# A change to a kernel

A Trainium2 kernel in Tile. Each change is traced through the code before it is run; then its result is given, and at the end why.

## The inputs

From the reference program:

~~~python
D_MODEL = 1024
BATCH = 1
SEQ = 512
DEPTH = 1
DN_HEADS = 8
DN_HEAD_DIM = 128
DN_WIDTH = DN_HEADS * DN_HEAD_DIM
CONV_K = 5
CHUNK = 64
MLA_HEADS = 8
Q_LORA = 512
KV_LORA = 256
NOPE_DIM = 128
ROPE_DIM = 64
V_DIM = 128
QK_DIM = NOPE_DIM + ROPE_DIM
MLA_WIDTH = MLA_HEADS * V_DIM
ROPE_THETA = 10000.0
Q_BLOCK = 128
N_EXPERTS = 16
CAPACITY_FACTOR = 2
D_EXPERT = 1024
N_BRANCHES = 2
N_MOD = 6
EPS = 1e-6
IN_SPLITS = (3 * DN_WIDTH,
             DN_WIDTH,
             2 * DN_HEADS,
             2 * DN_HEADS,
             Q_LORA,
             KV_LORA,
             ROPE_DIM,
             N_BRANCHES * D_MODEL)
N_IN = sum(IN_SPLITS)
kernel_name = 'hybrid_gdn_mla_ec_block'
~~~

The reference program's inputs, by name, type and shape:

~~~text
x: float32 [1, 512, 1024]
c: float32 [1, 1024]
positions: int32 [1, 512]
w_mod: float32 [1, 1024, 6144]
b_mod: float32 [1, 6144]
g_mix: float32 [1, 1024]
w_in: float32 [1, 1024, 7008]
conv_w: float32 [1, 5, 3072]
a_log: float32 [1, 2, 8]
dt_bias: float32 [1, 2, 8]
dn_o_gain: float32 [1, 128]
q_gain: float32 [1, 512]
w_uq: float32 [1, 512, 1536]
kv_gain: float32 [1, 256]
w_ukv: float32 [1, 256, 2048]
w_o_dn: float32 [1, 1024, 1024]
w_o_mla: float32 [1, 1024, 1024]
w_out: float32 [1, 1024, 1024]
g_ffn: float32 [1, 1024]
w_router: float32 [1, 1024, 16]
w_gate: float32 [1, 16, 1024, 1024]
w_up: float32 [1, 16, 1024, 1024]
w_down: float32 [1, 16, 1024, 1024]
g_final: float32 [1024]
~~~

## The kernel

This version passes the check below. Parts that the changes do not touch are left out, as marked.

~~~python
from contextlib import ExitStack
import numpy as np
import concourse.bass as bass
import concourse.tile as tile
from concourse import mybir
from concourse._compat import with_exitstack
F32 = mybir.dt.float32
F32R = mybir.dt.float32r
BF16 = mybir.dt.bfloat16
I32 = mybir.dt.int32
AF = mybir.ActivationFunctionType
OP = mybir.AluOpType
AX = mybir.AxisListType
PSUM = bass.MemoryType.PSUM
DRAM = bass.MemoryType.DRAM
EPS = 1e-6
S = 512
D = 1024
NE = 16
CAP = 64
COL_Z = 3072
COL_B = 4096
COL_CQ = 4128
COL_CKV = 4640
COL_KR = 4896
COL_G = 4960
INV_FREQ = [float.fromhex(s) for s in (
# ... lines 28 to 33 left out
def block_kernel(ctx: ExitStack, tc: tile.TileContext, x, c, positions, w_mod, b_mod, g_mix, w_in, conv_w,
# ... lines 35 to 38 left out
    def tap(name, ap):
        if dbg is not None and name in dbg:
            sp.dma_start(dbg[name], ap)
    regions = []
    def close_all():
        for r in reversed(regions):
            r.close()
    ctx.callback(close_all)
    class Region:
        def __init__(self, name, side="right", space=None, bufs=1):
            kw = {} if space is None else {"space": space}
            if space is None:
                kw["side"] = side
            regions.append(self)
            self.stack = ExitStack()
            self.pool = self.stack.enter_context(tc.tile_pool(name=name, bufs=bufs, reuse_waits="tile", **kw))
        def __call__(self, name, n=512, dt=F32, bufs=1, tag=None, p=128):
            shape = [p] + (list(n) if isinstance(n, (list, tuple)) else [n])
            return self.pool.tile(shape, dt, name=name, bufs=bufs, tag=tag or name)
        def close(self):
            self.stack.close()
# ... lines 60 to 62 left out
    dram = ctx.enter_context(tc.tile_pool(name="scratch", bufs=1, space=DRAM))
    pmm = Region("pmm", space=PSUM)
    def bank(name, bufs=2, reg=None):
        return (reg or pmm)(name if reg else "mm", 512, bufs=bufs)
    def mm(o, lhsT, rhs, start=True, stop=True):
        return pe.matmul(o, lhsT, rhs, start=start, stop=stop)
    def mm3(o, lh, ll, rh, rl, start, stop):
        mm(o, lh, rh, start, False)
        mm(o, lh, rl, False, False)
        mm(o, ll, rh, False, stop)
    def sub(eng, o, a, b):
        eng.tensor_tensor(o, a, b, op=OP.subtract)
    def split(hi, lo, src, eng=None):
        act.activation(hi, src, AF.Copy)
        sub(eng or dve, lo, src, hi.bitcast(F32))
# ... lines 78 to 81 left out
    sil32 = cmx("sil32", [8, 32])
    dve.tensor_copy(sil32, sil_c[:, :, None].to_broadcast([128, 8, 32]))
    jp = cmx("jp", 128, I32)
    pool.iota(jp, pattern=[[1, 128]], base=0, channel_multiplier=-1)
    ident = cst("ident", 128)
    dve.tensor_scalar(ident, jp, 0.0, None, op0=OP.is_equal)
# ... lines 88 to 94 left out
    iot = cst("iot", 64)
    pool.iota(iot, pattern=[[1, 64]], base=1, channel_multiplier=0, allow_small_or_imprecise_dtypes=True)
    rc = cmx("rc", 4)
    vec = cmx("vec", 128)
    vecT = cmx("vecT", 128)
    mod_d = dram.tile([1, 6144], F32, name="mod_d")
    W_BUFS = 4
    lo_eng, lo_n = [0], [3]
    def wload(W, c0, n, kt, kh, by=sp):
        Wr = W.rearrange("(k p) n -> p k n", p=128)
        res = []
        for i in range(0, kt, kh):
            v = wst("wraw", 1024, bufs=W_BUFS)[:, :kh * n].rearrange("p (k n) -> p k n", k=kh)
            by.dma_start(v, Wr[:, i:i + kh, c0:c0 + n])
            res.append(v)
        return res
    def lo_engine():
        lo_eng[0] += 1
        return dve if lo_eng[0] % lo_n[0] == 0 else pool
    def wsplit(raws, n=128, c=0, eng=None):
        hi, lo = wst("wh", 1024, F32R, bufs=2), wst("wl", 1024, F32R, bufs=2)
        kh = raws[0].shape[1]
        kt = kh * len(raws)
        hv = hi[:, :kt * n].rearrange("p (k n) -> p k n", k=kt)
        lv = lo[:, :kt * n].rearrange("p (k n) -> p k n", k=kt)
        eng = eng or lo_engine()
        for i, r in enumerate(raws):
            q = slice(i * kh, (i + 1) * kh)
            split(hv[:, q], lv[:, q], r[:, :, c:c + n], eng)
        return hv, lv
    def acc8(ps, hi, lo, rh, rl, kt=8):
        for k in range(kt):
            mm3(ps, hi[:, k], lo[:, k], rh(k), rl(k), k == 0, k == kt - 1)
# ... lines 128 to 131 left out
    def proj_tiles(cols, W=None, rh=h_hi, rl=h_lo, by=(sp,), to=bank):
        W = w_in[0] if W is None else W
        i = 0
        for c0 in cols:
            raws = wload(W, c0, 256, 8, 4, by[0])
            for s in range(2):
                hi, lo = wsplit(raws, 128, 128 * s)
                ps = to(("pja", "pjb")[i % 2])
                acc8(ps, hi, lo, rh, rl)
                yield i, ps
                i += 1
    def mod_pieces(bb, reg, preg, wbuf):
        ps_m = bank("mod", 1, preg)
        bm = reg("bm", 512)
        for g in range(4):
            act.dma_start(bm[32 * g:32 * g + 32], b_mod[:, (bb * 4 + g) * 512:(bb * 4 + g + 1) * 512].to_broadcast([32, 512]))
        wr = w_mod[0].rearrange("(p j) n -> p j n", j=8)
        for j in range(8):
            for u in range(2):
                w = wbuf()
                sp.dma_start(w, wr[:, j, bb * 2048 + u * 1024:bb * 2048 + u * 1024 + 1024])
                for v in range(2):
                    g = 2 * u + v
                    mm(ps_m[32 * g:32 * g + 32, :], sil32[:, j, :], w[:, 512 * v:512 * v + 512], j == 0, j == 7)
                yield
        dve.tensor_tensor(bm, ps_m, bm, op=OP.add)
        if bb:
            for g in range(4):
                act.dma_start(mod_d[:, (bb * 4 + g) * 512:(bb * 4 + g + 1) * 512], bm[32 * g:32 * g + 1])
        yield bm
    p0 = Region("p0", space=PSUM)
    lat = [bank(f"lat{i}", 1, p0) for i in range(5)]
# ... lines 164 to 189 left out
    for j in range(8):
        p = bank("mm")
        for t in range(4):
            pe.transpose(p[:, 128 * t:128 * (t + 1)], xt[t][:, 128 * j:128 * (j + 1)], ident)
        xT.append(pre(f"xT{j}", 512))
        (dve.tensor_copy if j % 2 else act.copy)(xT[j], p)
    ABc = cmx("ABc", 16)
# ... lines 197 to 225 left out
    def lat_raw(hf, i):
        raw = wst("wraw", 1024, bufs=W_BUFS).rearrange("p (k n) -> p k n", k=4)
        c0 = lat_cols[i]
        sp.dma_start(raw, w_in[0].rearrange("(k p) n -> p k n", p=128)[:, 4 * hf:4 * hf + 4, c0:c0 + 256])
        return raw
    def lat_half(hf, i, raw):
        hi, lo = wsplit([raw], 256, eng=pool if hf == 0 and i != 1 else dve)
        for l, r in ((hi, h_hi), (hi, h_lo), (lo, h_hi)):
            for s in range(2):
                for k in range(4):
                    j, c = 4 * hf + k, slice(128 * s, 128 * s + 128)
                    mm(lat[2 * i + s], l[:, k, c], r(j), j == 0 and l is hi and r is h_hi, j == 7 and l is lo)
    mod_half(0)
    raws = [lat_raw(0, i) for i in range(3)]
    mod_half(1)
    lat.append(bank("lat5", 1, p0))
    pre.close()
    attn_d = dram.tile([8, 128, 512], F32, name="attn_d")
    mp = Region("mla")
    def tmp(name, tag, dt=F32, bufs=2):
        return mp(name, 512, dt, bufs, tag)
    def hl(name, n):
        t = [mp(f"{name}{i}", 1024, F32R) for i in range(n)]
        return [v[:, :512] for v in t], [v[:, 512:] for v in t]
    SC = 192.0 ** -0.5
# ... lines 251 to 254 left out
    fv = mp("ckvf", [4, 512], tag="pt", bufs=2)
    sqk = [tmp("sq", "t0") for _ in range(2)]
    for i in range(2):
        act.activation(sqk[i], lat[i], AF.Square)
# ... lines 259 to 274 left out
        ps = lat[2 + i]
# ... lines 276 to 307 left out
    MAGIC = 12582912.0
    C1, C2 = 6.28125, 0.0019350051879882812
    C3 = 2.0 * np.pi - C1 - C2
    PI = 3.1415925
# ... lines 312 to 328 left out
    def early(name, first):
        return bank("pT", 3, pm) if first else bank(name)
    def rope(ps, first):
        xh, xl, xs = tmp("rx", "t0", F32R), tmp("rl", "t2", F32R, 1), tmp("xs", "t3", F32, 1)
        split(xh, xl, ps)
        pp = early("rope", first)
        mm(pp, perm, xh, True, False)
        mm(pp, perm, xl, False, True)
        dve.tensor_tensor(xs, ps, cosT, op=OP.mult)
        r = tmp("rr", "t1")
        dve.tensor_tensor(r, pp, sinT, op=OP.mult)
        dve.tensor_tensor(r, r, xs, op=OP.add)
        return r
    kr = rope(kr_ps, True)
    tap("kr", kr)
    KH, KL = mp("KH", 512, F32R), mp("KL", 512, F32R)
# ... lines 345 to 395 left out
        ps = bank("qn")
# ... lines 397 to 399 left out
        ps = early("kn", h < 2)
# ... lines 401 to 405 left out
    def stage_b(h):
        qn, kn = st_["qk", h]
        QS = st_["QS", h]
# ... lines 409 to 422 left out
    def stage_c(h):
# ... lines 424 to 426 left out
        def turn(k):
            ps = bank("pT", 3, pm)
            for t in range(4):
                pe.transpose(ps[:, 128 * t:128 * t + 128], pt_[:, t, 128 * k:128 * k + 128], ident)
            pTh, pTl = tmp("pTh", "pTh", F32R), tmp("pTl", "pTl", F32R)
            split(pTh, pTl, ps)
            return pTh, pTl
        ahead = [turn(0)]
        for k in range(4):
            if k < 3:
                ahead.append(turn(k + 1))
            pTh, pTl = ahead[k]
            o = 128 * (h % 4)
# ... lines 440 to 457 left out
    def chunked(v):
        return v.rearrange("p (c n) -> p c n", n=64)
    def permuted(o, i, put):
        ic = chunked(i)
        put(o[:, :, 0], ic[:, 0:4])
        put(o[:, ::-1, 1], ic[:, 4:8])
    halves = lambda v: v.rearrange("p (t c n) -> p t c n", t=4, c=2)
    beta, nbeta, gu, negc, bt = [cmx(n, [2, 4, 8]) for n in ("beta", "nbeta", "gu", "negc", "bt")]
    E = cmx("E", [2, 4, 4, 8])
    ssq_q, ssq_k = cmx("ssq_q", [4, 8]), cmx("ssq_k", [4, 8])
    o_reg = Region("o_reg", "left")
    o_acc = [o_reg(f"o{t}", [8, 128]) for t in range(4)]
    fill = Region("fill", "left")
    kq_d = dram.tile([4, 128, 2048], F32, name="kq_d")
    tok_d = dram.tile([2, 4, 128, 1024], F32, name="tok_d")
    int_d = dram.tile([2, 4, 128, 512], F32, name="int_d")
    nd_d = [dram.tile([128, 1024], F32, name=f"nd{g}") for g in range(2)]
    td_d = [dram.tile([128, 1024], F32, name=f"td{g}") for g in range(2)]
    tt_d = [dram.tile([128, 1024], F32, name=f"tt{g}") for g in range(2)]
    def hview(d, e, h):
        return d[e].rearrange("t p (h n) -> p t h n", h=8)[:, :, h, :]
# ... lines 479 to 482 left out
    dp = Region("prep")
    pp_ = Region("pprep", space=PSUM)
    Mbd, Lbd, Mpk, Spk = [], [], [], []
    for ty in range(2):
        m, l, mk, sk = dp(f"Mbd{ty}", 128), dp(f"Lbd{ty}", 128), dp(f"Mpk{ty}", 64), dp(f"Spk{ty}", 64)
        dve.memset(m, 0.0)
        dve.memset(l, 0.0)
        for cc in range(2):
            q = slice(64 * cc, 64 * cc + 64)
            fwd = cc == ty
            j = jp[q, q]
            dve.tensor_scalar(m[q, q], j, 0.0, None, op0=OP.is_ge if fwd else OP.is_le)
            dve.tensor_scalar(l[q, q], j, 0.0, None, op0=OP.is_lt if fwd else OP.is_gt)
            dve.tensor_scalar(mk[q], j, 0.0, None, op0=OP.is_ge if fwd else OP.is_le)
            dve.tensor_scalar(sk[q], j, 0.0, None, op0=OP.is_gt if fwd else OP.is_lt)
        Mbd.append(m)
        Lbd.append(l)
        Mpk.append(mk)
        Spk.append(sk)
    Ohalf = dp("Ohalf", [2, 128])
    dve.memset(Ohalf, 0.0)
    for cc in range(2):
        dve.memset(Ohalf[64 * cc:64 * cc + 64, cc, :], 1.0)
    def decays():
        al = dp("al", [2, 16])
        for i, v in enumerate((a_log, dt_bias)):
            pool.dma_start(al[:, i, :], bass.AP(tensor=v.tensor, offset=v.offset, ap=[[0, 128], [1, 16]]))
        raw = wload(w_in[0], COL_B, 32, 8, 8)
        bh, bl = wsplit(raw, 32)
        ps = bank("ba")
        acc8(ps[:32], bh, bl, h_hi, h_lo)
        baT = dp("baT", 512, p=32, tag="gM", bufs=2)
        permuted(halves(baT), ps[:32], dve.tensor_copy)
        ps = bank("tok", 1, pp_)
        for t in range(4):
            pe.transpose(ps[:, 32 * t:32 * t + 32], baT[:, 128 * t:128 * t + 128], ident[:32, :32])
        ba = dp("ba", [4, 32])
        dve.tensor_copy(ba, ps[:, :128].rearrange("p (t n) -> p t n", t=4))
        sg = dp("sg", [4, 16])
        act.activation(sg, ba[:, :, 0:16], AF.Sigmoid)
        t_ = [dp(f"sp{i}", [4, 16]) for i in range(5)]
        bc = lambda v: v[:, None, :].to_broadcast([128, 4, 16])
        dve.tensor_tensor(t_[0], ba[:, :, 16:32], bc(al[:, 1, :]), op=OP.add)
        dve.tensor_scalar(t_[1], t_[0], 0.0, None, op0=OP.max)
        dve.tensor_scalar(t_[2], t_[0], 0.0, None, op0=OP.min)
        dve.scalar_tensor_tensor(t_[2], t_[1], -1.0, t_[2], op0=OP.mult, op1=OP.add)
        act.activation(t_[2], t_[2], AF.Exp)
        act.activation(al[:, 0, :], al[:, 0, :], AF.Exp)
        dve.tensor_scalar(t_[3], t_[2], 2.0, None, op0=OP.add)
        dve.reciprocal(t_[3], t_[3])
        dve.tensor_tensor(t_[2], t_[2], t_[3], op=OP.mult)
        dve.tensor_tensor(t_[3], t_[2], t_[2], op=OP.mult)
        dve.tensor_scalar(t_[4], t_[3], 1.0 / 17, 1.0 / 15, op0=OP.mult, op1=OP.add)
        for n in (13, 11, 9, 7, 5, 3, 1):
            dve.tensor_tensor(t_[4], t_[4], t_[3], op=OP.mult)
            dve.tensor_scalar(t_[4], t_[4], 1.0 / n, None, op0=OP.add)
        dve.tensor_tensor(t_[4], t_[4], t_[2], op=OP.mult)
        dve.scalar_tensor_tensor(t_[4], t_[4], 2.0, t_[1], op0=OP.mult, op1=OP.add)
        dve.scalar_tensor_tensor(t_[4], t_[4], -1.0, bc(al[:, 0, :]), op0=OP.mult, op1=OP.mult)
        for ty in range(2):
            for cc in range(2):
                q = slice(64 * cc, 64 * cc + 64)
                d = ty ^ cc
                dve.tensor_copy(beta[q, ty], sg[q, :, 8 * d:8 * d + 8])
                dve.tensor_copy(gu[q, ty], t_[4][q, :, 8 * d:8 * d + 8])
        ps = bank("tok", 1, pp_)
        for ty in range(2):
            for i, w in enumerate((Mbd[ty], Lbd[ty], Ohalf[:, 0, :], Ohalf[:, 1, :])):
                mm(ps[:, 128 * ty + 32 * i:128 * ty + 32 * i + 32], w, gu[:, ty].rearrange("p t h -> p (t h)"))
        act.activation(E.rearrange("p y k t h -> p (y k t h)"), ps[:, :256], AF.Exp)
        dve.tensor_scalar(negc, E[:, :, 0], -1.0, None, op0=OP.mult)
    wm = Region("wm")
    mod_g = mod_pieces(1, wm, pp_, lambda: wm("wm", 1024, bufs=2))
    z_d = dram.tile([8, 128, 512], F32, name="z_d")
    sg_d = dram.tile([16, 128, 512], F32, name="sg_d")
    fill_q = [sp]
    def filler():
        for c0, n, fn, dst in ((COL_Z, 1024, AF.Silu, z_d), (COL_G, 2048, AF.Sigmoid, sg_d)):
            for i, ps in proj_tiles(range(c0, c0 + n, 256), by=fill_q):
                zz = fill("zz", 512, bufs=2)
                act.activation(zz, ps, fn)
                act.dma_start(dst[i], zz)
                yield
    fill_g = filler()
    kq = [dp(f"kq{h}", [4, 4, 64]) for h in range(8)]
    kf, qf = [v[:, :, 0:4:3] for v in kq], [v[:, :, 1:3] for v in kq]
    def conv(ps, ft, sl):
        cv = dp("cv", 512, bufs=2)
        w = lambda d: vecT[:, 24 * d + ft:24 * d + ft + 1]
        act.activation(cv, ps, AF.Copy, scale=w(2))
        for d in (0, 1, 3, 4):
            s = d - 2
            if s < 0:
                dve.scalar_tensor_tensor(cv[:, -s:], ps[:, :512 + s], w(d), cv[:, -s:], op0=OP.mult, op1=OP.add)
            else:
                dve.scalar_tensor_tensor(cv[:, :512 - s], ps[:, s:], w(d), cv[:, :512 - s], op0=OP.mult, op1=OP.add)
        permuted(sl, cv, lambda o, i: act.activation(o, i, AF.Silu))
    def to_tok(src, e, h, scale=None):
        ps = bank("tok", 1, pp_)
        for t in range(4):
            pe.transpose(ps[:, 128 * t:128 * t + 128], src[:, 128 * t:128 * t + 128], ident)
        tk = dp("tk", 512, bufs=2)
        if scale is None:
            act.activation(tk, ps, AF.Copy)
        else:
            for t in range(4):
                act.activation(tk[:, 128 * t:128 * t + 128], ps[:, 128 * t:128 * t + 128], AF.Copy, scale=scale[:, t:t + 1])
        act.dma_start(hview(tok_d, e, h), tk.rearrange("p (t n) -> p t n", t=4))
        tap(f"tok{e}_{h}", tk)
    for e, base, feat in ((0, 8, kf), (1, 0, qf)):
        for h, ps in proj_tiles(range(128 * base, 128 * base + 1024, 256)):
            f = feat[h]
            if e == 0:
                kc = dp("kc", 512, bufs=1)
                f = halves(kc)
            conv(ps, base + h, f)
            if e == 0:
                pool.tensor_copy(feat[h], f)
            for _ in range(2):
                next(mod_g, None)
            sq = dp("sq", 512, bufs=4)
            act.activation(halves(sq), f, AF.Square)
            if h % 4 == 0:
                sqs = []
            sqs.append(sq)
            if e:
                sp.dma_start(kq_d.rearrange("t p (h n) -> p t h n", h=8)[:, :, h, :], kq[h].rearrange("p t s n -> p t (s n)"))
            if e == 0:
                to_tok(kc, 0, h)
                if h == 5:
                    decays()
            if h % 4 < 3:
                continue
            ss = bank("pja", 1, pp_)
            for i in range(4):
                mm(ss[32 * i:32 * i + 32, :], ones[:, :32], sqs[i])
            rn = dp("rn", 512)
            act.activation(rn, ss, AF.Copy)
            ps = bank("tok", 1, pp_)
            for t in range(4):
                pe.transpose(ps[:, 128 * t:128 * t + 128], rn[:, 128 * t:128 * t + 128], ident)
            dve.tensor_copy((ssq_q if e else ssq_k)[:, :, h - 3:h + 1], ps.rearrange("p (t h n) -> p t h n", t=4, h=4)[:, :, :, 0])
        if e == 0:
            rk2 = dp("rk2", [4, 8])
            dve.tensor_scalar(ssq_k, ssq_k, EPS, None, op0=OP.add)
            dve.reciprocal(rk2, ssq_k)
            act.activation(ssq_k, ssq_k, AF.Sqrt)
            for ty in range(2):
                dve.tensor_tensor(beta[:, ty], beta[:, ty], rk2, op=OP.mult)
            dve.tensor_scalar(nbeta, beta, -1.0, None, op0=OP.mult)
            dve.tensor_tensor(bt, beta, E[:, :, 1], op=OP.mult)
    b64 = lambda v: v[:, :, None].to_broadcast([128, 8, 64])
    bh8 = lambda v: v[:, None, :].to_broadcast([128, 8, 64])
    h8 = lambda v: v.rearrange("p (h n) -> p h n", h=8)
    def blocks(ty):
        for d in range(2):
            cc = d ^ ty
            for b in range(2):
                for th in range(2):
                    yield 64 * d + 32 * b + 16 * th, 64 * cc + 32 * b, th, 32 * b
    lanes_ap = lambda td, l0, n=16: td[l0:l0 + n, :].rearrange("l (j i) -> j l i", j=32)
    FT, FV = 0, 1
    for t in range(4):
        Dt = []
        for ty in range(2):
            gM = dp("gM", 512, bufs=2)
            pool.tensor_tensor(h8(gM), bh8(Mpk[ty]), b64(gu[:, ty, t]), op=OP.mult)
            psd = bank("pjb", 1, pp_)
            mm(psd, Lbd[ty], gM)
            Dx, Di = dp("Dx", 512, bufs=4), dp("Di", 512, bufs=4)
            act.activation(Dx, psd, AF.Exp)
            pool.tensor_tensor(h8(Di), h8(Dx), bh8(Mpk[ty]), op=OP.mult)
            dve.tensor_tensor(h8(Dx), h8(Dx), bh8(Spk[ty]), op=OP.mult)
            dve.tensor_tensor(h8(Dx), h8(Dx), b64(nbeta[:, ty, t]), op=OP.mult)
            Dt.append((Dx, Di))
        tt = slice(128 * t, 128 * t + 128)
        for g in range(2):
            pv = bank("gkq", 2, pp_).rearrange("p (h e n) -> p h e n", h=4, e=2)
            hs = slice(4 * g, 4 * g + 4)
            for h in range(4):
                for cc in range(2):
                    q = slice(64 * cc, 64 * cc + 64)
                    mm(pv[q, h], kf[4 * g + h][:, t, cc], kq[4 * g + h][:, t, 2 * cc:2 * cc + 2][:, ::1 - 2 * cc])
            for e in range(2):
                for ty in range(2):
                    D_ = h8(Dt[ty][e])
                    dst = nAv(ty, t) if e == 0 else D_
                    dve.tensor_tensor(dst[:, hs], pv[:, :, e], D_[:, hs], op=OP.mult)
        for ty in range(2):
            act.dma_start(int_d[ty, t], Dt[ty][1])
        for _ in range(FT):
            next(fill_g)
    def inverses(ty):
        nl, pr, T = lan("nl", 1024), lan("pr", 1024), lan("lanT", 1024)
        for l0, r0, th, c0 in blocks(ty):
            sp.dma_start(lanes_ap(nd_d[ty], l0),
                         nA[ty][th][r0:r0 + 32].rearrange("p (th n) -> p th n", n=64)[:, :, c0:c0 + 32])
        sp.dma_start(pr, nd_d[ty])
        dve.tensor_copy(nl[0:64], pr[0:64])
        dve.tensor_copy(nl[64:128], pr[64:128][:, ::-1])
        pool.memset(T, 0.0)
        pool.memset(T[:, 0:1024:33], 1.0)
        sq3 = lambda v: v.rearrange("p (a b) -> p a b", a=32)
        T3, n3 = sq3(T), sq3(nl)
        for i in range(1, 32):
            pv = pr[:, :i * i].rearrange("p (a b) -> p a b", a=i)
            nb = n3[:, 0:i, i][:, None, :].to_broadcast([128, i, i])
            dve.tensor_tensor(pv, T3[:, 0:i, 0:i], nb, op=OP.mult)
            dve.tensor_reduce(T3[:, 0:i, i], pv, axis=AX.X, op=OP.add)
        To, Tt = pr, nl
        dve.tensor_copy(To[0:64], T[0:64])
        dve.tensor_copy(To[64:128], T[64:128][:, ::-1])
        dve.tensor_copy(sq3(Tt)[0:64], T3[0:64].rearrange("p a b -> p b a"))
        dve.tensor_copy(sq3(Tt)[64:128], T3[64:128].rearrange("p a b -> p b a")[:, ::-1, ::-1])
        sp.dma_start(td_d[ty], To)
        sp.dma_start(tt_d[ty], Tt)
    inverses(0)
    lo_n[0] = 6
    for h, ps in proj_tiles(range(2048, 3072, 256), to=lambda n: bank(n, 1, pp_)):
        sl = dp("sq", 512, bufs=4)
        for _ in range(0):
            next(mod_g, None)
        conv(ps, 16 + h, halves(sl))
        to_tok(sl, 1, h, ssq_k[:, :, h])
        for _ in range(FV):
            next(fill_g)
    pp_.close()
    wm.close()
    dp.close()
    if stop <= 1.5:
        return
    fill_q[0], lo_n[0] = act, 2
    dp = Region("steps")
    ps_ = Region("psteps", space=PSUM)
    Sst = dp("Sst", [8, 2, 128])
    h8 = lambda v: v.rearrange("p (h n) -> p h n", h=8)
    v4 = lambda v: v.rearrange("p (h n) -> p h n", h=4)
    W = {}
    def level(s):
        ty, t = (0, s) if s < 4 else (1, 7 - s)
        corner = []
        for cc in range(2):
            b = 0 if cc == ty else 1
            corner.append((64 * cc + 32 * b, 64 * cc + 32 * (1 - b), 32 * (1 - b)))
        if s in (0, 4):
            W["TtC"] = dp("TtC", [4, 8, 32])
            for d in range(2):
                for b in range(2):
                    l0, r0 = 64 * d + 32 * b, 64 * (d ^ ty) + 32 * b
                    sp.dma_start(W["TtC"][r0:r0 + 32].rearrange("p t h n -> p (t h) n"), lanes_ap(tt_d[ty], l0, 32))
            for n, k in (("Tbd", 2), ("ibd", 2), ("Mb", 1), ("Qb", 1)):
                W[n] = []
                for i in range(k):
                    z = dp(n, 1024, bufs=k)
                    pool.memset(z, 0.0)
                    W[n].append(h8(z))
        Tbd, ibd, Mb, Qb, TtC = W["Tbd"][s % 2], W["ibd"][s % 2], W["Mb"][0], W["Qb"][0], W["TtC"]
        kq_ = dp("kq", [8, 2, 128]) if s else None
        ktok = dp("ktok", [8, 128], bufs=2)
        vtok = dp("vtok", [8, 128], bufs=2)
        for d in range(2):
            for b in range(2):
                l0, r0 = 64 * d + 32 * b + 8 * t, 64 * (d ^ ty) + 32 * b
                q = slice(r0, r0 + 32)
                sp.dma_start(Tbd[q, :, q], lanes_ap(td_d[ty], l0, 8))
        sp.dma_start(vtok, h8(tok_d[1, t]))
        if s:
            sp.dma_start(kq_, kq_d[t].rearrange("p (h c n) -> p h c n", h=8, c=2))
        sp.dma_start(ktok, h8(tok_d[0, t]))
        for cc in range(2):
            q = slice(64 * cc, 64 * cc + 64)
            sp.dma_start(ibd[q, :, q], h8(int_d[ty, t])[q])
        for rs_, rd, cl in corner:
            pool.tensor_copy(Mb[rs_:rs_ + 32, :, rd:rd + 32], nAv(ty, t)[rs_:rs_ + 32, :, cl:cl + 32])
        ev = lambda v, o: v.rearrange("p (a o) n -> p o a n", o=2)[:, o]
        def corners(lhs, rhs, row, put):
            ps = bank("I", 1, ps_)[:, :128].rearrange("p (a n) -> p a n", a=4)
            rows = [row(c) for c in corner]
            place = rows, [r for r in (0, 32, 64, 96) if r not in rows]
            for a in range(4):
                for o in range(2):
                    for c, r in zip(corner, place[o]):
                        mm(ps[r:r + 32, a], lhs(2 * a + o, c), rhs(2 * a + o, c))
            for o in range(2):
                for c, r in zip(corner, place[o]):
                    act.activation(put(c, o), ps[r:r + 32], AF.Copy)
        corners(lambda h, c: Mb[:, h, c[1]:c[1] + 32], lambda h, c: TtC[:, t, h, :], lambda c: c[1],
                lambda c, o: ev(Qb, o)[c[1]:c[1] + 32, :, c[0]:c[0] + 32])
        corners(lambda h, c: Qb[:, h, c[0]:c[0] + 32], lambda h, c: Tbd[:, h, c[1]:c[1] + 32], lambda c: c[0],
                lambda c, o: ev(Tbd, o)[c[0]:c[0] + 32, :, c[1]:c[1] + 32])
        return ty, t, kq_, ktok, vtok, Tbd, ibd
    def step(s, L):
        ty, t, kq_, ktok, vtok, Tbd, ibd = L
        dirs = (ty, 1 - ty)
        col = lambda v, h: v[:, ty, t, h:h + 1]
        Qs = {}
        if s:
            for g in range(2):
                pK, pQ = [v4(bank(n, 1, ps_)) for n in "YQ"]
                Qs[g] = o_acc[t][:, 4 * g:4 * g + 4, :] if s < 4 else dp("Qs", [4, 128], bufs=2)
                for e, o in enumerate((pK, pQ)):
                    for h in range(4):
                        for cc in range(2):
                            c = 64 * (e ^ cc)
                            mm(o[64 * cc:64 * cc + 64, h, :], kq_[:, 4 * g + h, cc, c:c + 64], Sst[:, 4 * g + h, dirs[cc], :])
                for h in range(4):
                    hd = 4 * g + h
                    dve.scalar_tensor_tensor(vtok[:, hd, :], pK[:, h, :], col(negc, hd), vtok[:, hd, :], op0=OP.mult, op1=OP.add)
                for h in range(4):
                    act.activation(Qs[g][:, h, :], pQ[:, h, :], AF.Copy, scale=col(E[:, :, 0], 4 * g + h))
        if 0 < s < 7:
            dec = E[:, ty, 2:4, t, :].rearrange("p d h -> p h d")[:, :, ::1 - 2 * ty]
            for h in range(0, 8, 4):
                pool.tensor_tensor(Sst[:, h:h + 4], Sst[:, h:h + 4], dec[:, h:h + 4, :, None].to_broadcast([128, 4, 2, 128]), op=OP.mult)
        vns = []
        for g in range(2):
            hs = slice(4 * g, 4 * g + 4)
            pV = v4(bank("V", 1, ps_))
            for h in range(4):
                mm(pV[:, h, :], Tbd[:, 4 * g + h, :], vtok[:, 4 * g + h, :])
            if s < 7:
                v_ = vtok[:, hs, :]
                dve.tensor_tensor(v_, pV, bt[:, ty, t, hs][:, :, None].to_broadcast([128, 4, 128]), op=OP.mult)
            vn = dp("vn", [4, 128], bufs=2)
            for h in range(4):
                act.activation(vn[:, h, :], pV[:, h, :], AF.Copy, scale=col(beta, 4 * g + h))
            vns.append(vn)
        for g in range(2):
            if s < 7:
                pS = [v4(bank("S", 2, ps_)) for _ in range(2)]
                for h in range(4):
                    for cc in range(2):
                        q = slice(64 * cc, 64 * cc + 64)
                        mm(pS[cc][:, h, :], ktok[q, 4 * g + h, :], vtok[q, 4 * g + h, :])
                for cc in range(2):
                    o = Sst[:, 4 * g:4 * g + 4, dirs[cc], :]
                    if s == 0:
                        act.activation(o, pS[cc], AF.Copy)
                    else:
                        dve.tensor_tensor(o, o, pS[cc], op=OP.add)
        for g in range(2):
            pI = v4(bank("I", 1, ps_))
            for h in range(4):
                mm(pI[:, h, :], ibd[:, 4 * g + h, :], vns[g][:, h, :])
            oo = o_acc[t][:, 4 * g:4 * g + 4, :]
            if s == 0:
                act.activation(oo, pI, AF.Copy)
            elif s < 4:
                dve.tensor_tensor(oo, pI, oo, op=OP.add)
            else:
                dve.tensor_tensor(Qs[g], pI, Qs[g], op=OP.add)
                pool.tensor_tensor(oo, oo, Qs[g], op=OP.add)
    L = level(0)
    for s in range(8):
        if s == 2:
            inverses(1)
        Ln = level(s + 1) if s < 7 else None
        step(s, L)
        L = Ln
    for t in range(4):
        tap(f"o{t}", o_acc[t])
    for _ in fill_g:
        pass
    ps_.close()
    dp.close()
    lan.close()
    nAr.close()
    hTr.close()
    fill.close()
    if stop <= 2:
        return
    NB, NO = 17, 10
    exw = [Region(f"exw{b}") for b in range(3)]
    EQ = {}
    def ring(n, w, dt=F32):
        return exw[n % NB]("exw", 2048, dt)[:, :w]
    last = [(0, 256), (256, 256), (512, 256), (768, 128), (896, 128)]
    def order():
        q = [(m, 0, k) for k in range(4) for m in range(2)]
        for e in range(1, NE - 1):
            q += [(m, e - (m == 2), k) for m in (0, 2, 1) for k in range(4)]
        q += [(m, NE - 1, k) for m in range(2) for k in range(4)]
        return q + [(2, NE - 2, k) for k in range(4)] + [(2, NE - 1, k) for k in range(len(last))]
    parts = order()
    def load_quarters(n0, n1):
        for n in range(n0, n1):
            m, e, k = parts[n]
            W = (w_gate, w_up, w_down)[m][0, e].rearrange("(p j) n -> p j n", j=8)
            src = W[:, :, last[k][0]:sum(last[k])] if m == 2 and e == NE - 1 else W[:, 2 * k:2 * k + 2]
            EQ[parts[n]] = ring(n, src.shape[1] * src.shape[2]).rearrange("p (j n) -> p j n", j=src.shape[1])
            sp.dma_start(EQ[parts[n]], src)
    def quarter(*part):
        if part not in EQ:
            n = parts.index(part)
            load_quarters(n, n + 1)
        return EQ.pop(part)
    x1r = Region("x1r")
    xa = x1r("xa", [4, 1024])
    x1_tile = lambda t, name: xa[:, t]
    rt = Region("route")
    mgr = Region("mgr")
    ymr = Region("ymr")
    dp = Region("mix")
    px = Region("pmix", space=PSUM)
    def hl8(reg, name):
        return [reg(f"{name}{j}", 1024, F32R) for j in range(8)]
    def tmp(name, bufs=2):
        return dp(name, 512, bufs=bufs)
    am = hl8(mgr, "am")
    for j in range(8):
        a_ = tmp("a_", 3)
        sp.dma_start(a_, attn_d[j])
        split(am[j][:, :512], am[j][:, 512:], a_)
    ssq = dp("ssq", [4, 8])
    for t in range(4):
        for h in range(8):
            sq = dp("sqo", 128, bufs=2)
            if t:
                dve.scalar_tensor_tensor(sq, o_acc[t][:, h, :], 1.0, o_acc[t][:, h, :], op0=OP.mult, op1=OP.mult, accum_out=ssq[:, t, h:h + 1])
            else:
                act.activation(sq, o_acc[t][:, h, :], AF.Square, accum_out=ssq[:, t, h:h + 1])
    dve.tensor_scalar(ssq, ssq, 1.0 / 128, EPS * EPS * 128, op0=OP.mult, op1=OP.add)
    dve.scalar_tensor_tensor(ssq, ssq_q, EPS * 128, ssq, op0=OP.mult, op1=OP.add)
    act.activation(ssq, ssq, AF.Sqrt)
    dve.reciprocal(ssq, ssq)
    for t in range(4):
        dve.tensor_tensor(o_acc[t], o_acc[t], ssq[:, t, :][:, :, None].to_broadcast([128, 8, 128]), op=OP.mult)
    oz = []
    for h in range(8):
        ps = bank("oT", 2, px)
        for t in range(4):
            pe.transpose(ps[:, 128 * t:128 * t + 128], o_acc[t][:, h, :], ident)
        zz = tmp("zo")
        oz.append(dp(f"oz{h}", 1024, F32R))
        sp.dma_start(zz, z_d[h])
        pc, zc = chunked(ps), chunked(zz)
        for a, b in ((pc[:, 0:8:2], zc[:, 0:4]), (pc[:, 1:8:2][:, ::-1], zc[:, 4:8])):
            dve.scalar_tensor_tensor(b, a, vecT[:, 126:127], b, op0=OP.mult, op1=OP.mult)
        split(oz[h][:, :512], oz[h][:, 512:], zz)
        tap(f"oz{h}", zz)
    o_reg.close()
    def mod_last():
        acc = [x1_tile(2 + i, f"macc{i}") for i in range(2)]
        wr = w_mod[0].rearrange("(p j) n -> p j n", j=8)
        for i, v in enumerate(acc):
            for j in range(8):
                w = x1_tile(j % 2, "mw")
                sp.dma_start(w, wr[:, j, 4096 + 1024 * i:4096 + 1024 * (i + 1)])
                s_ = sil_c[:, j:j + 1]
                if j == 0:
                    dve.tensor_scalar(v, w, s_, None, op0=OP.mult)
                elif j in ():
                    act.activation(w, w, AF.Copy, scale=s_)
                    pool.tensor_tensor(v, v, w, op=OP.add)
                else:
                    dve.scalar_tensor_tensor(v, w, s_, v, op0=OP.mult, op1=OP.add)
                yield
        bm = dp("bm", 512, tag="zo", bufs=2)
        for g in range(4):
            sp.dma_start(bm[32 * g:32 * g + 1], b_mod[:, 4096 + 512 * g:4608 + 512 * g])
        ps = bank("oT", 2, px)
        for g in range(4):
            mm(ps[32 * g:32 * g + 32], ones[:, :32], acc[g // 2][:, 512 * (g % 2):512 * (g % 2) + 512])
        for g in range(4):
            r = slice(32 * g, 32 * g + 1)
            dve.tensor_tensor(bm[r], ps[r], bm[r], op=OP.add)
            sp.dma_start(mod_d[:, 4096 + 512 * g:4608 + 512 * g], bm[r])
        yield
    mod_m = mod_last()
    mla_y = []
    for i, ps in proj_tiles(range(0, 1024, 256), w_o_mla[0], lambda k: am[k][:, :512], lambda k: am[k][:, 512:]):
        sg = tmp("sg", 3)
        sp.dma_start(sg, sg_d[8 + i])
# ... lines 956 to 958 left out
        dve.tensor_tensor(y, ps, sg, op=OP.mult)
        mla_y.append(y)
        for _ in range(1 + i % 2):
            next(mod_m, None)
    load_quarters(0, 3)
    mg = hl8(mgr, "am")
    def w_raw(kp, cs, raw):
        raw = raw.rearrange("p (k n) -> p k n", k=2)
        sp.dma_start(raw, w_out[0].rearrange("(k p) n -> p k n", p=128)[:, 2 * kp:2 * kp + 2, cs])
        return raw
    def w_split(j, raw):
        hl = ymr("W", 1024, F32R, tag=f"ym{j}") if j < 4 else dp(f"W{j}", 1024, F32R)
        split(hl[:, :512], hl[:, 512:], raw[:, j % 2], pool if j % 3 == 1 else dve)
        Wt.append(hl)
    raws, Wt = [], []
    for i, ps in proj_tiles(range(0, 1024, 256), w_o_dn[0], lambda k: oz[k][:, :512], lambda k: oz[k][:, 512:]):
        sg = tmp("sg", 3)
        sp.dma_start(sg, sg_d[i])
        dve.tensor_tensor(sg, ps, sg, op=OP.mult)
# ... lines 978 to 980 left out
        for _ in range(1 + i % 2):
            next(mod_m, None)
        if 2 <= i < 6:
            raws.append(w_raw(i - 2, slice(0, 512), x1_tile(i - 2, f"raw{i}")))
        if i in (5, 6):
            w_split(i - 5, raws[0])
# ... lines 987 to 992 left out
    dp = Region("outp")
# ... lines 994 to 997 left out
    gt1 = dp("gt1", 1024)
    sp.dma_start(gt1, mod_d[:, 2048:3072].to_broadcast([128, 1024]))
    for t in range(4):
        sp.dma_start(x1[t], x[0, 128 * t:128 * t + 128, :])
# ... lines 1002 to 1020 left out
        def __init__(self, w):
            self.w = w
            self.hk = dp("hk", [8, 128], bufs=2)
            self.lg = bank("lg", 2, px)
        def half(self, hf, src):
            ps = bank("h2T", 2, px)
            for k in range(4):
                pe.transpose(ps[:, 128 * k:128 * k + 128], src(4 * hf + k), ident)
            hk = self.hk[:, 4 * hf:4 * hf + 4, :]
            act.copy(hk, ps.rearrange("p (k n) -> p k n", k=4))
            self.mms(hf)
        def mms(self, hf):
            for k in range(4):
                j = 4 * hf + k
                mm(self.lg[32 * k:32 * k + 32, :128], self.w[:, j, :], self.hk[:, j, :], hf == 0, hf == 1)
        def sum(self):
            lT = dp("lT", 128)
            act.copy(lT, self.lg[:, :128])
            mm(self.lg[:, 128:144], lT, fold)
            return self.lg[:, 128:144]
# ... lines 1041 to 1062 left out
    def largest(t, src):
        for r in range(8):
            m8 = top[t][:, 8 * r:8 * r + 8]
            dve.max(m8, src)
            yield
            if r < 7:
                dve.match_replace(ck[t], m8, src, -1.0)
                src = ck[t]
            yield
    def larger(o, t, u):
        dve.tensor_tensor(o, top[t], top[u][:, ::-1], op=OP.max)
    def more(n):
        for _ in range(n):
            next(two, None)
    L = {}
    for nb in range(2):
        cs = slice(512 * nb, 512 * nb + 512)
        if nb:
            Wt = []
            for kp in range(4):
                raw = w_raw(kp, cs, rw("raw", 1024, bufs=3))
                (pool if kp < 2 else dve).tensor_tensor(raw, raw, gt1[:, None, cs].to_broadcast([128, 2, 512]), op=OP.mult)
                w_split(2 * kp, raw)
                w_split(2 * kp + 1, raw)
            rw.close()
            exw.append(Region(f"exw{NO}", "left"))
            load_quarters(3, NO + 1)
        for t in range(4):
            tk = slice(128 * t, 128 * t + 128)
            if nb == 0 and t == 2:
# ... lines 1093 to 1097 left out
                lc = Logits(wr)
                act.copy(lc.hk, shk[:, 0:8][:, :, None].to_broadcast([128, 8, 128]))
            if nb == 0 and t == 3:
                lc.mms(0)
                lc.mms(1)
                dve.tensor_copy(c16, lc.sum())
                pool.tensor_tensor(wg_[:, :, 0:16], wr[:, :, 0:16], shk[:, 8:16][:, :, None].to_broadcast([128, 8, 16]), op=OP.mult)
            if nb:
                L[t] = Logits(wg_)
# ... lines 1107 to 1122 left out
            if nb:
# ... lines 1124 to 1139 left out
                if t < 2:
                    for _ in largest(t, pa):
                        pass
                if t == 1:
                    larger(ck[2][:, 0:64], 0, 1)
                tap(f"x1_{t}", x1[t])
    for _ in largest(3, pa):
# ... lines 1147 to 1162 left out
    def spread(v, q):
        c = slice(512 * q, 512 * q + 512)
        ps = bank("mm")
        mm(ps, ones[0:1, :], v[0:1, c])
        act.activation(v[:, c], ps, AF.Copy)
# ... lines 1168 to 1174 left out
    pth = bank("mm")
    pe.transpose(pth[:, :16], thr16.to_broadcast([16, 128]), ident[:16, :16])
    b4 = lambda v: v[:, None, :].to_broadcast([128, 4, 16])
    slt = wk_("slt", [4, 16])
    sel, eq = [wk_(n, [4, 16], BF16) for n in ("sel", "eq")]
    dve.tensor_tensor(sel, aff, b4(pth[:, :16]), op=OP.is_gt)
    dve.tensor_tensor(eq, aff, b4(pth[:, :16]), op=OP.is_equal)
    def counts(v, w=None):
        flat = lambda u: u.rearrange("p t e -> p (t e)")
        terms = [(slice(0, 64), upto, flat(v))]
        terms += [(slice(16 * t + 16, 64), ones_b, v[:, t, :][:, None, :].to_broadcast([128, 3 - t, 16])) for t in range(3)]
        if w is not None:
            terms += [(slice(0, 64), ones_b, w[:, t, :][:, None, :].to_broadcast([128, 4, 16])) for t in range(4)]
        ps = bank("mm")
        for i, (c, l, r) in enumerate(terms):
            mm(ps[:, c], l, r, i == 0, i == len(terms) - 1)
        return ps[:, :64].rearrange("p (t e) -> p t e", t=4)
# ... lines 1192 to 1196 left out
    def halves_of(j):
        xh, xl = wk_("xh", [4, 128], F32R, bufs=2), wk_("xl", [4, 128], F32R, bufs=2)
        act.activation(xh, xs[:, j], AF.Copy)
        sub(pool, xl, xs[:, j], xh.bitcast(F32))
        return xh, xl
    def group(g):
        o = wk_("OG", [4, 4, 64], F32R)
        e4 = slt[:, :, 4 * g:4 * g + 4][:, :, :, None].to_broadcast([128, 4, 4, 64])
        for h in (slice(0, 2), slice(2, 4)):
            dve.tensor_tensor(o[:, h], iot[:, None, None, :].to_broadcast([128, 2, 4, 64]), e4[:, h], op=OP.is_equal)
        XE[g] = {}
        OG[g] = o
    def gather(g, j0, n):
        ps = bank("mm")
# ... lines 1211 to 1227 left out
    def onehot(i):
        return [OG[i // 2].bitcast(F32)[:, t, 2 * (i % 2):2 * (i % 2) + 2].rearrange("p e c -> p (e c)") for t in range(4)]
    def gates(i):
        oh = onehot(i)
        ps = bank("mm")
        for t in range(4):
            mm(ps[:, :2], oh[t], aff[:, t, 2 * i:2 * i + 2], t == 0, t == 3)
        for s in range(2):
            for q in range(2):
                dve.tensor_copy(gate[64 * q:64 * q + 64, 2 * i + s:2 * i + s + 1], ps[64 * s:64 * s + 64, s:s + 1])
    def rows(i):
        ps = bank("mm")
        for t in range(4):
            pe.transpose(ps[:, 128 * t:128 * t + 128], onehot(i)[t], ident)
        OHT[i] = wk_("OHT", 512, F32R)
        act.activation(OHT[i], ps, AF.Copy)
# ... lines 1244 to 1253 left out
    def scatter_mms(i, yb, c0, w):
        def add(h, ps):
            c = ya[:, 2 * h:2 * h + 2, c0:c0 + w]
            return lambda: dve.tensor_tensor(c, ps[:, :2 * w].rearrange("p (t n) -> p t n", t=2), c, op=OP.add)
        adds = []
        for h in range(2):
            ps = bank("sc", 2, pe_)
            for t in range(2):
                tk, o = slice(256 * h + 128 * t, 256 * h + 128 * t + 128), ps[:, w * t:w * t + w]
                mm(o, OHT[i][:, tk], yb[:, :w], True, False)
                mm(o, OHT[i][:, tk], yb[:, w:2 * w], False, True)
            adds.append(add(h, ps))
        return adds
    def scatter(i, ye):
        halves_ = []
        for c in range(0, D, 512):
            yh, yl = wk_("yh", 512, F32R, bufs=2, tag="xh"), wk_("yl", 512, F32R, bufs=2, tag="xl")
            split(yh, yl, ye[:, c:c + 512])
            halves_.append((c, yh, yl))
        for c, yh, yl in halves_:
            for t in range(4):
# ... lines 1275 to 1278 left out
                dve.tensor_tensor(y[t][:, c:c + 512], ps, y[t][:, c:c + 512], op=OP.add)
                yield
    yb = []
    ssq = wk_("ssq3", [4, 5])
    ya, y = xa, x1
    hid, SG, hT_ = {}, {}, {}
    def products(m, e, of=range(4)):
        s_ = slice(64 * (e % 4), 64 * (e % 4) + 64)
        if (m, e) not in hid:
            hid[m, e] = bank(("wg", "wu")[m], 1, pe_)
        for hf in of:
            w = quarter(m, e, hf)
            for j in range(2 * hf, 2 * hf + 2):
                for q in range(2):
                    done = mm(hid[m, e][64 * q:64 * q + 64, :], XE[e // 4][j // 2][:, j % 2, s_],
                              w[:, j % 2].rearrange("p (a h b) -> p h a b", h=2, b=4)[:, q], j == 0, j == 7)
        return done
    def activated(e):
        SG[e] = wk_("sg_", 512)
        act.activation(SG[e], hid.pop((0, e)), AF.Silu)
        dve.scalar_tensor_tensor(SG[e], hid.pop((1, e)), gate[:, e:e + 1], SG[e], op0=OP.mult, op1=OP.mult)
    def turned(e):
        ps = bank("hTp", 1, pe_)
        for q in range(4):
            pe.transpose(ps[:, 128 * q:128 * q + 128], SG[e].rearrange("p (a b) -> p b a", b=4)[:, q, :], ident)
        hT_[e] = late[:, 0:512] if e == NE - 2 else wk_("sg_", 512)
        act.activation(hT_[e], ps, AF.Copy)
    def turned_(e):
        yield
        turned(e)
        yield
    def lhid(e):
        return lambda j: hT_[e][:, 128 * (j % 4) + 64 * (j // 4):128 * (j % 4) + 64 * (j // 4) + 64]
    def down(e, between=()):
        between = iter(between)
        o_, lh, ps = slice(64 * (e % 2), 64 * (e % 2) + 64), lhid(e), bank("dnp", 1, pe_)
        for hf in range(4):
            w = quarter(2, e, hf)
            for j in range(2 * hf, 2 * hf + 2):
                for q in range(2):
                    done = mm(ps[64 * q:64 * q + 64, :], lh(j), w[:, j % 2, 512 * q:512 * q + 512], j == 0, j == 7)
            next(between, None)
        if e == 0:
            with tc.issue_after(done.ins):
                spread(gt2, 0)
                spread(gt2, 1)
# ... lines 1325 to 1327 left out
    for n in range(8):
        m, hf = n % 2, n // 2
        if m == 0 and hf:
            with tc.issue_after(done.ins):
                gather(0, 2 * hf, 2)
        done = products(m, 0, [hf])
    gates(0)
    pe_order = ctx.enter_context(ExitStack())
    pe_order.enter_context(tc.manual_schedule(engines={pe.engine}))
    for e in range(NE - 1):
# ... lines 1338 to 1343 left out
        for k in range(4):
            products(0, e + 1, [k])
            next(between, None)
            if k == 2:
                turned(e)
# ... lines 1349 to 1352 left out
        for _ in between:
            pass
        if e % 2 == 0:
            rows(i)
# ... lines 1357 to 1371 left out
    def square(c, t, on):
        v = y[t][:, last[c][0]:sum(last[c])]
        j, q = ring(12 * NE + 1 + t, last[c][1]), ssq[:, t, c:c + 1]
        if on is dve:
            dve.scalar_tensor_tensor(j, v, 1.0, v, op0=OP.mult, op1=OP.mult, accum_out=q)
        else:
            act.activation(j, v, AF.Square, accum_out=q)
    def summed(c):
        cs = slice(last[c][0], sum(last[c]))
        for t in range(4):
            square(c, t, dve if t >= (4, 4, 3, 2, 2)[c] else act)
            if c < len(last) - 1:
                pool.tensor_tensor(y[t][:, cs], y[t][:, cs], gfin[:, cs], op=OP.mult)
    adds = []
    load_quarters(parts.index((2, e, 0)), len(parts))
    sp.dma_start(gfin, g_final.rearrange("(o n) -> o n", o=1).to_broadcast([128, 1024]))
    for c, (c0, w) in enumerate(last + [(D, 0)]):
        if w:
# ... lines 1390 to 1400 left out
        if w:
            yb.append(wk_("yb", 512, F32R, bufs=2, tag="xl" if c % 2 else "xh"))
            n = slice(c0, c0 + w)
            act.activation(yb[c][:, :w], ye[:, n], AF.Copy)
# ... lines 1405 to 1427 left out
_INS = ['x', 'c', 'positions', 'w_mod', 'b_mod', 'g_mix', 'w_in', 'conv_w', 'a_log', 'dt_bias', 'dn_o_gain',
        'q_gain', 'w_uq', 'kv_gain', 'w_ukv', 'w_o_dn', 'w_o_mla', 'w_out', 'g_ffn', 'w_router', 'w_gate',
        'w_up', 'w_down', 'g_final']
def rope_consts():
    rc = np.zeros((128, 4), np.float32)
    rc[:, 0] = np.tile(np.array(INV_FREQ, np.float32), 4)
    rc[:, 1] = np.tile(np.repeat(np.array([-1.0, 1.0], np.float32), 32), 2)
    return rc
def kernel(**inputs):
# ... lines 1437 to 1440 left out
    for name in _INS:
        a = np.ascontiguousarray(inputs[name])
        arrays[f"in_{name}_dram"] = a
        args.append(nc.dram_tensor(f"in_{name}_dram", a.shape, mybir.dt.from_np(a.dtype), kind="ExternalInput").ap())
    rc = rope_consts()
    arrays["in_rope_c_dram"] = rc
    args.append(nc.dram_tensor("in_rope_c_dram", rc.shape, F32, kind="ExternalInput").ap())
    args.append(nc.dram_tensor("out_0_dram", (1, S, D), F32, kind="ExternalOutput").ap())
    with tile.TileContext(nc) as tc:
        block_kernel(tc, *args)
    r = run_bass_kernel_spmd(nc, [arrays], core_ids=[0])
    return r.results[0]["out_0_dram"]
~~~

## The check

Each version is built for the chip and then run in the instruction-level simulator with its race detector on. The run must end, and the outputs must be finite and agree with the reference within bounds. A version can fail by a data race, a semaphore race, a deadlock, NaN or inf, wrong values, a read of memory that it has not written, or a refusal by the build. The simulator fills memory that was never written with NaN and refuses most reads of bytes that still belong to an earlier tile. Tile gives a tile its slot at its first write; tiles of one tag take their slots in the order in which the code first writes them, while other ready work may be reordered; a deadlock over slots is found when the kernel is built.

## Change 1, to the kernel above

~~~diff
--- before.py
+++ after.py
@@ -589,7 +589,15 @@
                 act.activation(tk[:, 128 * t:128 * t + 128], ps[:, 128 * t:128 * t + 128], AF.Copy, scale=scale[:, t:t + 1])
         act.dma_start(hview(tok_d, e, h), tk.rearrange("p (t n) -> p t n", t=4))
         tap(f"tok{e}_{h}", tk)
-    for e, base, feat in ((0, 8, kf), (1, 0, qf)):
+    vals = []
+    for h, ps in proj_tiles(range(2048, 3072, 256)):
+        vals.append(dp("val", 512, bufs=4, tag=("Dx", "Di")[h % 2]))
+        conv(ps, 16 + h, halves(vals[h]))
+        for _ in range(2):
+            next(mod_g, None)
+        if h == 5:
+            decays()
+    for e, base, feat in ((1, 0, qf), (0, 8, kf)):
         for h, ps in proj_tiles(range(128 * base, 128 * base + 1024, 256)):
             f = feat[h]
             if e == 0:
@@ -598,19 +606,14 @@
             conv(ps, base + h, f)
             if e == 0:
                 pool.tensor_copy(feat[h], f)
-            for _ in range(2):
-                next(mod_g, None)
             sq = dp("sq", 512, bufs=4)
             act.activation(halves(sq), f, AF.Square)
             if h % 4 == 0:
                 sqs = []
             sqs.append(sq)
-            if e:
+            if e == 0:
                 sp.dma_start(kq_d.rearrange("t p (h n) -> p t h n", h=8)[:, :, h, :], kq[h].rearrange("p t s n -> p t (s n)"))
-            if e == 0:
                 to_tok(kc, 0, h)
-                if h == 5:
-                    decays()
             if h % 4 < 3:
                 continue
             ss = bank("pja", 1, pp_)
@@ -641,7 +644,9 @@
                 for th in range(2):
                     yield 64 * d + 32 * b + 16 * th, 64 * cc + 32 * b, th, 32 * b
     lanes_ap = lambda td, l0, n=16: td[l0:l0 + n, :].rearrange("l (j i) -> j l i", j=32)
-    FT, FV = 0, 1
+    FT = 1
+    for h in range(8):
+        to_tok(vals[h], 1, h, ssq_k[:, :, h])
     for t in range(4):
         Dt = []
         for ty in range(2):
@@ -689,6 +694,7 @@
             nb = n3[:, 0:i, i][:, None, :].to_broadcast([128, i, i])
             dve.tensor_tensor(pv, T3[:, 0:i, 0:i], nb, op=OP.mult)
             dve.tensor_reduce(T3[:, 0:i, i], pv, axis=AX.X, op=OP.add)
+            yield i
         To, Tt = pr, nl
         dve.tensor_copy(To[0:64], T[0:64])
         dve.tensor_copy(To[64:128], T[64:128][:, ::-1])
@@ -696,22 +702,13 @@
         dve.tensor_copy(sq3(Tt)[64:128], T3[64:128].rearrange("p a b -> p b a")[:, ::-1, ::-1])
         sp.dma_start(td_d[ty], To)
         sp.dma_start(tt_d[ty], Tt)
-    inverses(0)
-    lo_n[0] = 6
-    for h, ps in proj_tiles(range(2048, 3072, 256), to=lambda n: bank(n, 1, pp_)):
-        sl = dp("sq", 512, bufs=4)
-        for _ in range(0):
-            next(mod_g, None)
-        conv(ps, 16 + h, halves(sl))
-        to_tok(sl, 1, h, ssq_k[:, :, h])
-        for _ in range(FV):
-            next(fill_g)
+        yield 32
     pp_.close()
     wm.close()
     dp.close()
     if stop <= 1.5:
         return
-    fill_q[0], lo_n[0] = act, 2
+    lo_n[0] = 1000
     dp = Region("steps")
     ps_ = Region("psteps", space=PSUM)
     Sst = dp("Sst", [8, 2, 128])
@@ -802,11 +799,14 @@
                 mm(pV[:, h, :], Tbd[:, 4 * g + h, :], vtok[:, 4 * g + h, :])
             if s < 7:
                 v_ = vtok[:, hs, :]
-                dve.tensor_tensor(v_, pV, bt[:, ty, t, hs][:, :, None].to_broadcast([128, 4, 128]), op=OP.mult)
+                done = dve.tensor_tensor(v_, pV, bt[:, ty, t, hs][:, :, None].to_broadcast([128, 4, 128]), op=OP.mult)
             vn = dp("vn", [4, 128], bufs=2)
             for h in range(4):
                 act.activation(vn[:, h, :], pV[:, h, :], AF.Copy, scale=col(beta, 4 * g + h))
             vns.append(vn)
+            if s < 3:
+                with tc.issue_after(done.ins):
+                    upto_i(INV[s][g])
         for g in range(2):
             if s < 7:
                 pS = [v4(bank("S", 2, ps_)) for _ in range(2)]
@@ -832,10 +832,17 @@
             else:
                 dve.tensor_tensor(Qs[g], pI, Qs[g], op=OP.add)
                 pool.tensor_tensor(oo, oo, Qs[g], op=OP.add)
+    for _ in inverses(0):
+        pass
+    for _ in range(10):
+        next(fill_g)
+    fill_q[0], lo_n[0] = act, 2
+    INV, inv = ((10, 16), (20, 23), (28, 32)), inverses(1)
+    def upto_i(n):
+        while next(inv) < n:
+            pass
     L = level(0)
     for s in range(8):
-        if s == 2:
-            inverses(1)
         Ln = level(s + 1) if s < 7 else None
         step(s, L)
         L = Ln
~~~

### Trace

1. The diff, hunk by hunk.
 - A value loop now runs before the feature loop. It fills eight `vals` tiles under tags `Dx`/`Di`, does 16 calls of `next(mod_g, None)`, and calls `decays()` at h == 5.
 - The feature loop order becomes q, then k. Its two `next(mod_g, None)` calls per head go away, and the `kq_d` store moves to the k pass.
 - `FT` becomes 1, and `to_tok(vals[h], 1, h, ...)` runs before the t loop.
 - `inverses` becomes a generator (`yield i`, `yield 32`). Its early call and the old value loop are removed, and `lo_n` becomes 1000.
 - In `step`, the `bt` product is named `done`, and `upto_i` runs inside `tc.issue_after(done.ins)`.
 - After `step`, `inverses(0)` is drained, `fill_g` is advanced ten times, and `inv` is created. The call at s == 2 is removed.

2. Slots of `vals`. `dp("val", 512, bufs=4, tag=("Dx", "Di")[h % 2])` gives h = 0, 2, 4, 6 the four `Dx` slots and h = 1, 3, 5, 7 the four `Di` slots, each 512 fp32. Could the later `Dx` of t = 0 wait for ever? Its first write follows the eight `to_tok` calls in the code. Those transposes are the last readers of `vals` and need only `ssq_k`, `tok` and `tk`. The releases do not depend on the t loop, so there is no cycle, and the tags do not grow.

3. Are `ssq_k`, `beta` and `E` written before use? `decays()` at h == 5 of the value loop writes `beta`, `gu`, `E` and `negc`. The k pass ends with `dve.tensor_copy(...)` into `ssq_k` at h = 3 and 7, then `EPS`, `rk2`, `Sqrt`, `beta`, `nbeta` and `bt`. `to_tok(vals[h], 1, h, ssq_k[:, :, h])` follows all of it. The scale is the square-rooted value, as in the old order. `baT` shares `gM` and dies inside `decays`, before the first `gM` of the t loop.

4. Order q, then k. For e = 1, `f = feat[h]` writes slots 1:3 of `kq[h]`. For e = 0, `kc` is convolved and `pool.tensor_copy(feat[h], f)` writes slots 0 and 3. The store to `kq_d` sits after that copy in the e == 0 branch, so it sees all four slots. Tile orders the write and the DMA on the tile. `sqs` is restarted at h % 4 == 0 in both passes, and the target `(ssq_q if e else ssq_k)` still follows e.

5. The count for `mod_g`. `mod_g = mod_pieces(1, wm, pp_, ...)`. Its loops are `for j in range(8)` and `for u in range(2)`, with a bare `yield` at the level of `w = wbuf()`, so there are 16 yields.
 - After them come `dve.tensor_tensor(bm, ps_m, bm, op=OP.add)`, `if bb:` with four `act.dma_start(mod_d[:, (bb * 4 + g) * 512:...], bm[...])`, and `yield bm`. That tail runs on call 17.
 - Before the change: two calls per head over 16 heads make 32, so the tail ran at the first call of the ninth head.
 - After the change: h = 0 makes calls 1 and 2 (j = 0), h = 3 makes calls 7 and 8 (j = 3), and h = 7 makes calls 15 and 16. Call 16 runs j = 7, u = 1 and stops at that yield. No printed line makes call 17: the diff removes the pair from the feature loop, and the removed value loop had `range(0)`.
 - So the add and the four stores to `mod_d[:, 2048:4096]` are never emitted.

6. Does anything else write those columns? `mod_last` writes `mod_d[:, 4096 + 512 * g:...]`, which is 4096 to 6144. With bb = 0 the `if bb:` skips the store. The functions named as partly left out include `mod_pieces` and `mod_half`, but the printed body of the generator is continuous from `ps_m` to `yield bm`. `wm` and `pp_` are closed after the t loop, so a later advance would touch closed pools; unseen lines are not guessed at.

7. Who reads them? `sp.dma_start(gt1, mod_d[:, 2048:3072].to_broadcast([128, 1024]))` in the `outp` region reads 1024 columns that no printed line writes. `mod_d` is a DRAM tile from `scratch`, so those bytes are the simulator's NaN fill. `gt1` then scales `raw` for `w_out`. The read lies on every schedule, since the stores are absent from the program.

8. Generator `inverses`. `for _ in inverses(0): pass` runs all 31 trips and the two stores before `level(0)` reads `td_d[0]` and `tt_d[0]`. For `inv`, `INV` stops at 10, 16, 20, 23, 28 and 32 at (s, g) = (0,0) to (2,1). At 32 the tail has emitted `td_d[1]` and `tt_d[1]`. `level(4)` is called in the trip s = 3, after `step(2)`, so the data exists. `while next(inv) < n` stops exactly at each number and never runs the generator dry.

9. Does the edge from `done` close a cycle? `done` is the `bt` product of (s, g), and the edge goes to later VectorE instructions of `inverses(1)`. `done` needs `Tbd` and `vtok` of level s, both of type 0 for s < 4, and nothing from `inverses(1)`. The chain runs forward only.

10. PSUM and the fill count. `pp_` keeps `tok`, `mod`, `pja`, `pjb` and two `gkq`, six banks, plus two `mm`: eight. `fill_g` yields 8 + 16 = 24; four calls in the t loop and ten before the steps leave ten for the drain `for _ in fill_g`. The `mod` bank is written and never read, which leaves no waiter.

11. Weighing. Slots, order of statistics, inverses and edges close on the lines cited. The `mod_g` count does not: 16 calls reach the last weight piece, and the tail that fills `mod_d[:, 2048:4096]` needs a 17th. The forecast is that the run reaches the `gt1` load and reads DRAM that was never written; NaN in the output is the same fault seen later, so it ranks behind.

Verdict before the run: it reads memory that it has not written, or goes out of bounds (chance of passing: 4 in 100).

### Result

The version produced NaN or inf.

~~~text
NonfiniteError: mod_d_92 has 1024 nan elements, 100%
~~~

## Trying a fix

Step 5 of the trace found it, and step 7 names a reader: the generator gets 16 calls where its tail needs a 17th. The 1024 NaN elements of `mod_d_92` match the width of `mod_d[:, 2048:3072]`, read into `gt1`; columns 3072 to 4096 are unwritten too.

~~~diff
--- before.py
+++ after.py
@@ -598,4 +598,5 @@
         if h == 5:
             decays()
+    next(mod_g, None)
     for e, base, feat in ((1, 0, qf), (0, 8, kf)):
         for h, ps in proj_tiles(range(128 * base, 128 * base + 1024, 256)):
~~~

Call 17 follows the sixteenth weight piece, so the add reads a finished `ps_m` and the four stores fill `mod_d[:, 2048:4096]` while `wm` and `pp_` are still open. It adds no tile and no bank. The remaining risk is a second fault hidden behind the NaN, in the interleaved `inverses(1)` or the reordered feature passes; their counts and slots close on the printed lines. Chance of passing: 88 in 100.

The patched version passed the check.

The pass confirms that one further call, made before `wm` and `pp_` close, is enough. It does not show which load met the NaN, nor was the patched version run on a chip. The patch cures the fault: the four stores are now in the program. It gives up no part of the change. By the code, any place after the value loop and before `pp_.close()` and `wm.close()` would serve as well, such as just before the t loop.

## Why change 1 failed

The rule comes from the code and from Python: statements after a `yield` run only if the generator is advanced again, and `next(mod_g, None)` reports no call too few. Before the change, 32 calls covered the tail with room to spare. The message names `mod_d`, not the reading instruction. A chip would be harmed: `gt1` scales the `w_out` weights with whatever the DRAM held (not run).

The trace in hindsight. The cause forecast was right; the way it shows was not. Step 5 decided it, and step 7 found a read of those columns.

Step 11 is false in "NaN in the output is the same fault seen later, so it ranks behind": the message reports NaN in `mod_d` itself, so the NaN report is what the check met, and no other refusal came before it.

The recounts hold: 32 calls before, 24 `fill_g` yields less 4 and 10 leave 10, eight banks. The pass of the patched version, which keeps all of change 1, bears out steps 2, 3, 4, 8, 9 and 10 for the simulator only. Step 6 is false in naming `mod_pieces` as partly left out: its body is printed whole, and only the definition of `mod_half` is not shown. Step 6 set aside left-out lines; the message agrees that nothing filled the 1024 elements that were read.

To carry over. When a change moves or removes `next(gen, None)` calls, count the calls against the `yield`s in front of the work that must run, plus one, because work after a `yield` needs a further call. The default `None` hides only calls past the end of the generator; a missing call raises nothing with it or without it.
